# A change to a kernel

A Trainium2 kernel in Tile for eight cores. Each change is traced through the code before it is run; then its result is given, and at the end why.

## The inputs

From the reference program:

~~~python
D_MODEL = 1024
BATCH = 1
SEQ = 2048
DEPTH = 2
HEAD_DIM = 64
Q_HEADS = 8
KV_HEADS = 2
GROUP = Q_HEADS // KV_HEADS
ATTN_WIDTH = Q_HEADS * HEAD_DIM
KV_WIDTH = KV_HEADS * HEAD_DIM
WINDOW = 128
BLOCK = 128
POOL_WIDTH = D_MODEL - ATTN_WIDTH
POOL_WINDOWS = (2, 4, 8, 16)
POOL_GROUPS = len(POOL_WINDOWS)
POOL_GC = POOL_WIDTH // POOL_GROUPS
EVEN_IN = ATTN_WIDTH + 2 * KV_WIDTH + ATTN_WIDTH + POOL_WIDTH + POOL_WIDTH
EVEN_MIX = ATTN_WIDTH + POOL_WIDTH
CONV_WIDTH = D_MODEL
CONV_K = 31
ODD_IN = 3 * CONV_WIDTH
EPS = 1e-6
NEG = -1e30
N_EVEN = (DEPTH + 1) // 2
N_ODD = DEPTH // 2
kernel_name = "hybrid_swa_pool_conformer_sandwich"
_drawn_inputs = setup_float32
def setup_float32(seed: int = 0) -> dict:
    key = jax.random.key(0)
    ks = jax.random.split(key, 16)
    f32 = jnp.float32
    nrm = lambda k, shape, s: jax.random.normal(k, shape, f32) * s
    return {
        'x': nrm(ks[0], (BATCH, SEQ, D_MODEL), 1.0),
        'pre_norm': 1.0 + nrm(ks[1], (DEPTH, D_MODEL), 0.05),
        'post_norm': 1.0 + nrm(ks[2], (DEPTH, D_MODEL), 0.05),
        'a_w_in': nrm(ks[3], (N_EVEN, D_MODEL, EVEN_IN), D_MODEL ** -0.5),
        'a_sinks': nrm(ks[4], (N_EVEN, Q_HEADS), 0.5),
        'b_pool_w': nrm(ks[5], (N_EVEN, POOL_GROUPS, POOL_GC, POOL_GC), POOL_GC ** -0.5),
        'b_pool_scale': 1.0 + nrm(ks[6], (N_EVEN, POOL_WIDTH), 0.1),
        'ab_w_out': nrm(ks[7], (N_EVEN, EVEN_MIX, D_MODEL), EVEN_MIX ** -0.5),
        'c_w_in': nrm(ks[8], (N_ODD, D_MODEL, ODD_IN), D_MODEL ** -0.5),
        'c_dw_w': nrm(ks[9], (N_ODD, CONV_K, 1, CONV_WIDTH), CONV_K ** -0.5),
        'c_dw_b': nrm(ks[10], (N_ODD, CONV_WIDTH), 0.02),
        'c_ln_g': 1.0 + nrm(ks[11], (N_ODD, CONV_WIDTH), 0.05),
        'c_ln_b': nrm(ks[12], (N_ODD, CONV_WIDTH), 0.02),
        'c_w_out': nrm(ks[13], (N_ODD, CONV_WIDTH, D_MODEL), CONV_WIDTH ** -0.5),
    }
def setup_float32(seed=0):
    import zlib
    import numpy as np
    out = dict(_drawn_inputs(seed))
    spreads = {}
    factors = {'a_sinks': 4.598, 'c_ln_b': 4.863}
    for name, (base, spread) in spreads.items():
        noise = np.random.default_rng([zlib.crc32(name.encode()), seed]).standard_normal(out[name].shape)
        drawn = base * np.exp(spread * noise) if base else spread * noise
        out[name] = __import__('jax').numpy.asarray(drawn.astype(out[name].dtype))
    for name, factor in factors.items():
        out[name] = (out[name] * factor).astype(out[name].dtype)
    return out
def setup_inputs():
    return {k: jnp.asarray(v).astype(jnp.bfloat16) for k, v in setup_float32(0).items()}
~~~

## The kernel

This version passes the check below. Lines that stand in the diff are not repeated here, as marked.

~~~python
import numpy as np
import ml_dtypes
import concourse.bass as bass
import concourse.tile as tile
from concourse import mybir
BF = mybir.dt.bfloat16
F32 = mybir.dt.float32
AF = mybir.ActivationFunctionType
ALU = mybir.AluOpType
AX = mybir.AxisListType
D = 1024
EPS = 1e-6
NEG = -1e30
GROUPS = [list(range(8))]
def input_shard_spec():
    return {}
def _tables():
    bf = ml_dtypes.bfloat16
    ident = np.eye(128, dtype=np.float32)
    q = np.arange(128)[:, None]
    j = np.arange(128)[None, :]
    prev = (j > q)
    dist = np.where(prev, 128 + q - j, q - j).astype(np.float32)
# ... lines 24 to 33 stand in the diff
        percore[c, :, 0] = 1.0 if c > 0 else 0.0
        percore[c, :, 1] = 0.0 if c > 0 else 1.0
        for g, w in enumerate((2, 4, 8, 16)):
# ... lines 37 to 48 stand in the diff
    id_d = nc.inline_tensor(id_np, "k_idf")
# ... lines 50 to 55 stand in the diff
        ps = es.enter_context(tc.psum_pool(name="ps", bufs=8))
        wk = es.enter_context(tc.sbuf_pool(name="wk", bufs=2))
        dp = es.enter_context(tc.tile_pool(name="dp", bufs=1, space=bass.MemoryType.DRAM))
        s0 = ExitStack()
# ... lines 60 to 111 stand in the diff
        V.memset(onesf[:], 1.0)
        nhalf = wp.tile([128, 4], F32, name="nhalf")
        G.memset(nhalf[:], -0.5)
        def rstd_of(ss, n, name):
            r = wk.tile([128, 4], F32, name="rs_" + name, tag="rs" + name)
# ... lines 117 to 157 stand in the diff
        def wcols(w, lo):
            return lambda k: w[:, k, lo:lo + 128]
        def proj_heads(ps_ap, lo, g):
            for k in range(8):
                for b in range(2):
# ... lines 163 to 338 stand in the diff
                    T.matmul(cp[32 * gq:32 * gq + 32, :], cW[:, ct * 4 + gq, i, :], G4[:, ct * 4 + gq, i:i + 256],
# ... lines 340 to 345 stand in the diff
                for ct in range(8):
                    T.matmul(st[:, 2 * t + n:2 * t + n + 1], src[:, ct, t * 128:(t + 1) * 128], ones[:],
                             start=(ct == 0), stop=(ct == 7))
        stv = st[:].rearrange("p (t n) -> p n t", n=2)
        mu = wp.tile([128, 2], F32, name="mu")
        V.tensor_scalar(mu[:], stv[:, 0], 1.0 / D, None, ALU.mult)
        mu2 = wp.tile([128, 2], F32, name="mu2")
        V.tensor_tensor(mu2[:], mu[:], mu[:], ALU.mult)
        var = wp.tile([128, 2], F32, name="var")
        V.scalar_tensor_tensor(var[:], stv[:, 1], 1.0 / D, mu2[:], ALU.mult, ALU.subtract)
        rl = wp.tile([128, 2], F32, name="rl")
        G.tensor_scalar(rl[:], var[:], 0.0, EPS, ALU.max, ALU.add)
# ... lines 358 to 383 stand in the diff
            cc.wait_inc(cc.sems[0], inc, acquire=[ev])
        for rk in range(8):
            nc.sync.dma_start(out=out[0, rk * 256:(rk + 1) * 256, :].rearrange("(t p) d -> p t d", p=128),
                              in_=ev[:, rk, :].rearrange("p (t d) -> p t d", t=2))
~~~

## The check

Each version is built for the chip and then run in the instruction-level simulator with its race detector on. The run must end, and the outputs must be finite and agree with the reference within bounds. A version can fail by a data race, a semaphore race, a deadlock, NaN or inf, wrong values, a read of memory that it has not written, or a refusal by the build. The simulator fills memory that was never written with NaN and refuses most reads of bytes that still belong to an earlier tile. Tile gives a tile its slot at its first write; tiles of one tag take their slots in the order in which the code first writes them, while other ready work may be reordered; a deadlock over slots is found when the kernel is built.

## Change 1, to the kernel above

~~~diff
--- before.py
+++ after.py
@@ -24,10 +24,9 @@
     slopes = 2.0 ** (-8.0 * np.arange(1, 9) / 8)
     bias = np.stack([-s * dist for s in slopes], axis=1).reshape(128, 1024)
     lt = (q <= j).astype(np.float32)
-    ut = (q > j).astype(np.float32)
     m32 = np.tile(np.eye(32, dtype=np.float32), (4, 1))
-    cb = np.concatenate([ident, bias, np.tile(lt, (1, 4)), np.tile(ut, (1, 4)),
-                         prev.astype(np.float32) * NEG, m32], axis=1)
+    ca = np.concatenate([ident, m32], axis=1)
+    cb = np.concatenate([bias, np.tile(lt, (1, 4)), prev.astype(np.float32) * NEG], axis=1)
     pm = np.tile(prev, (1, 4)).astype(np.int16)
     percore = np.zeros((8, 128, 66), np.float32)
     for c in range(8):
@@ -37,12 +36,13 @@
             for t in range(16):
                 cnt = min(w, t + 1) if c == 0 else w
                 percore[c, :, 2 + g * 16 + t] = w / cnt
-    return cb.astype(bf), pm, percore, ident
+    return ca.astype(bf), cb.astype(bf), pm, percore, ident
 def kernel(tc, ins, outs):
     nc = tc.nc
     V, S, G, T = nc.vector, nc.scalar, nc.gpsimd, nc.tensor
     out = outs[0]
-    cb_np, pm_np, pc_np, id_np = _tables()
+    ca_np, cb_np, pm_np, pc_np, id_np = _tables()
+    ca_d = nc.inline_tensor(ca_np, "k_ca")
     cb_d = nc.inline_tensor(cb_np, "k_cb")
     pm_d = nc.inline_tensor(pm_np, "k_pm")
     pc_d = nc.inline_tensor(pc_np, "k_pc")
@@ -50,6 +50,7 @@
     NCB = cb_np.shape[1]
     x = ins["x"]
     pid = nc.partition_id()
+    pidg = G.partition_id()
     from contextlib import ExitStack
     with ExitStack() as es:
         wp = es.enter_context(tc.sbuf_pool(name="wp", bufs=1))
@@ -60,52 +61,57 @@
         l0 = s0.enter_context(tc.sbuf_pool(name="l0", bufs=1))
         def bank(shape, dt=F32):
             return ps.tile(shape, dt, name="bank", tag="bank")
+        wA = l0.tile([128, 8, 2304], BF, name="wA")
+        wO = l0.tile([128, 8, D], BF, name="wO")
         xs = l0.tile([128, 3, D], BF, name="xs")
-        nc.sync.dma_start(out=xs[:, 1:3, :], in_=x[0, bass.ds(pid * 256, 256), :].rearrange("(t p) d -> p t d", p=128))
+        ca = wp.tile([128, ca_np.shape[1]], BF, name="ca")
+        nc.scalar.dma_start(out=ca[:], in_=ca_d[:, :])
+        ident, m32 = ca[:, 0:128], ca[:, 128:160]
+        rowsA = l0.tile([16, 128], BF, name="rowsA")
+        nc.scalar.dma_start(out=rowsA[:], in_=ins["pre_norm"].rearrange("l (n p) -> (l n) p", p=128))
+        for t in (2, 1):
+            nc.sync.dma_start(out=xs[:, t, :], in_=x[0, bass.ds(pid * 256 + (t - 1) * 128, 128), :])
         nc.sync.dma_start(out=xs[:, 0, :], in_=x[0, bass.ds(((pid + 7) % 8) * 256 + 128, 128), :])
-        cb = wp.tile([128, NCB], BF, name="cb")
+        pc = wp.tile([128, 66], F32, name="pc")
+        nc.scalar.dma_start(out=pc[:], in_=pc_d[bass.ds(pid, 1), :, :].rearrange("o p f -> p (o f)"))
+        dww = wp.tile([31, D], BF, name="dww")
+        nc.scalar.dma_start(out=dww[:], in_=ins["c_dw_w"][0, :, 0, :])
+        cb = l0.tile([128, NCB], BF, name="cb")
         nc.scalar.dma_start(out=cb[:], in_=cb_d[:, :])
-        o = 0
-        ident = cb[:, o:o + 128]; o += 128
-        bias = cb[:, o:o + 1024]; o += 1024
-        ltm = cb[:, o:o + 512]; o += 512
-        utm = cb[:, o:o + 512]; o += 512
-        negp = cb[:, o:o + 128]; o += 128
-        m32 = cb[:, o:o + 32]; o += 32
+        bias = cb[:, 0:1024].rearrange("p (h j) -> p h j", h=8)
+        ltm = cb[:, 1024:1536]
+        negp = cb[:, 1536:1664]
         pmk = l0.tile([128, 512], mybir.dt.int16, name="pmk")
         nc.scalar.dma_start(out=pmk[:], in_=pm_d[:, :])
-        pc = wp.tile([128, 66], F32, name="pc")
-        nc.scalar.dma_start(out=pc[:], in_=pc_d[bass.ds(pid, 1), :, :].rearrange("o p f -> p (o f)"))
-        idf = wp.tile([128, 128], F32, name="idf")
-        nc.scalar.dma_start(out=idf[:], in_=id_d[:, :])
-        rows = l0.tile([44, 128], BF, name="rows")
-        r0 = 0
-        for src, n in ((ins["pre_norm"][0, :], 8), (ins["pre_norm"][1, :], 8), (ins["b_pool_scale"][0, :], 4),
-                       (ins["c_dw_b"][0, :], 8), (ins["c_ln_g"][0, :], 8), (ins["c_ln_b"][0, :], 8)):
-            nc.scalar.dma_start(out=rows[r0:r0 + n, :], in_=src.rearrange("(n p) -> n p", p=128))
-            r0 += n
-        dww = wp.tile([31, D], BF, name="dww")
-        nc.scalar.dma_start(out=dww[:], in_=ins["c_dw_w"][0, :, 0, :])
         sink = wp.tile([128, 8], BF, name="sink")
         nc.scalar.dma_start(out=sink[:], in_=ins["a_sinks"][0:1, :].partition_broadcast(128))
-        pgs = wp.tile([128, 2, D], BF, name="pgs")
-        wA = l0.tile([128, 8, 2304], BF, name="wA")
+        rowsB = l0.tile([28, 128], BF, name="rowsB")
+        r0 = 0
+        for src, n in ((ins["b_pool_scale"][0, :], 4), (ins["c_dw_b"][0, :], 8),
+                       (ins["c_ln_g"][0, :], 8), (ins["c_ln_b"][0, :], 8)):
+            nc.scalar.dma_start(out=rowsB[r0:r0 + n, :], in_=src.rearrange("(n p) -> n p", p=128))
+            r0 += n
         aw = ins["a_w_in"][0].rearrange("(k p) n -> p k n", p=128)
         for lo, hi in ((512, 768), (0, 512), (1280, 1792), (768, 1280), (1792, 2304)):
             nc.sync.dma_start(out=wA[:, :, lo:hi], in_=aw[:, :, lo:hi])
         pw = l0.tile([128, 4, 128], BF, name="pw")
         nc.sync.dma_start(out=pw[:], in_=ins["b_pool_w"][0].rearrange("g c d -> c g d"))
-        wO = l0.tile([128, 8, D], BF, name="wO")
         ow = ins["ab_w_out"][0]
         nc.sync.dma_start(out=wO[0:64, 0:4, :], in_=ow[0:256, :].rearrange("(k p) n -> p k n", p=64))
         nc.sync.dma_start(out=wO[64:128, 0:4, :], in_=ow[256:512, :].rearrange("(k p) n -> p k n", p=64))
         nc.sync.dma_start(out=wO[:, 4:8, :], in_=ow[512:1024, :].rearrange("(k p) n -> p k n", p=128))
+        pgs = wp.tile([128, 2, D], BF, name="pgs")
         for l in range(2):
             nc.sync.dma_start(out=pgs[:, l, :], in_=ins["post_norm"][l:l + 1, :].partition_broadcast(128))
-        wC = wp.tile([128, 8, 3072], BF, name="wC")
+        wab = wp.tile([128, 8, 2048], BF, name="wab")
+        wg = wp.tile([128, 8, 1024], BF, name="wg")
         cw = ins["c_w_in"][0].rearrange("(k p) n -> p k n", p=128)
-        for lo in (1024, 0, 1536, 512, 2048, 2560):
-            nc.sync.dma_start(out=wC[:, :, lo:lo + 512], in_=cw[:, :, lo:lo + 512])
+        for lo in (1024, 0, 1536, 512):
+            nc.sync.dma_start(out=wab[:, :, lo:lo + 512], in_=cw[:, :, lo:lo + 512])
+        nc.sync.dma_start(out=wg[:], in_=cw[:, :, 2048:3072])
+        idf = wp.tile([128, 128], F32, name="idf")
+        nc.sync.dma_start(out=idf[:], in_=id_d[:, :])
+        junk = wp.tile([128, D], BF, name="junk")
         ones = wp.tile([128, 1], BF, name="ones")
         V.memset(ones[:], 1.0)
         onesf = wp.tile([128, 128], F32, name="onesf")
@@ -117,41 +123,28 @@
             G.tensor_scalar(r[:, 0:n], ss, 1.0 / D, EPS, ALU.mult, ALU.add)
             G.tensor_tensor(r[:, 0:n], r[:, 0:n], nhalf[:, 0:n], ALU.pow)
             return r
-        vps = bank([128, 44], BF)
-        T.transpose(vps[:], rows[:], ident[0:44, 0:44])
-        vec = wp.tile([128, 44], F32, name="vec")
-        V.tensor_copy(vec[:], vps[:])
-        g0, g1, psc, dwb, lng, lnb = vec[:, 0:8], vec[:, 8:16], vec[:, 16:20], vec[:, 20:28], vec[:, 28:36], vec[:, 36:44]
-        sinkf = wp.tile([128, 8], F32, name="sinkf")
-        V.tensor_copy(sinkf[:], sink[:])
-        bias0 = l0.tile([128, 8, 128], BF, name="bias0")
-        V.scalar_tensor_tensor(bias0[:], negp.unsqueeze(1).broadcast_to([128, 8, 128]), pc[:, 1:2],
-                               bias.rearrange("p (h j) -> p h j", h=8), ALU.mult, ALU.add)
+        ms = es.enter_context(tc.manual_schedule(engines={mybir.EngineType.PE, mybir.EngineType.Activation,
+                                                          mybir.EngineType.DVE}))
+        vpa = bank([128, 16], BF)
+        T.transpose(vpa[:], rowsA[:], ident[0:16, 0:16])
+        pre = wp.tile([128, 16], F32, name="pre")
+        V.tensor_copy(pre[:], vpa[:])
+        g0, g1 = pre[:, 0:8], pre[:, 8:16]
+        def to_features(xn, gvec, dst, c0):
+            tp = bank([128, 8, 128], BF)
+            for k in range(8):
+                T.transpose(tp[:, k, :], xn[:, k * 128:(k + 1) * 128], ident)
+            V.tensor_tensor(dst[:, 0:5, c0:c0 + 128], tp[:, 0:5], gvec[:, 0:5].unsqueeze(2).broadcast_to([128, 5, 128]), ALU.mult)
+            for k in range(5, 8):
+                S.activation(dst[:, k, c0:c0 + 128], tp[:, k], AF.Copy, scale=gvec[:, k:k + 1])
         hT = l0.tile([128, 8, 384], BF, name="hT")
         ss0 = wp.tile([128, 3], F32, name="ss0")
-        for t in (1, 2, 0):
-            junk = wk.tile([128, D], BF, name="junk", tag="junk")
+        for t in (2, 1, 0):
             S.activation(junk[:], xs[:, t, :], AF.Square, accum_out=ss0[:, t:t + 1])
             r = rstd_of(ss0[:, t:t + 1], 1, "a")
             xn = wk.tile([128, D], BF, name="xn", tag="xn")
             V.tensor_scalar(xn[:], xs[:, t, :], r[:, 0:1], None, ALU.mult)
-            tp = bank([128, 8, 128], BF)
-            for k in range(8):
-                T.transpose(tp[:, k, :], xn[:, k * 128:(k + 1) * 128], ident)
-            V.tensor_tensor(hT[:, :, t * 128:(t + 1) * 128], tp[:], g0.unsqueeze(2).broadcast_to([128, 8, 128]), ALU.mult)
-        wtp = bank([128, 8, 32], BF)
-        for ct in range(8):
-            T.transpose(wtp[:, ct, 0:31], dww[:, ct * 128:(ct + 1) * 128], ident[0:31, 0:31])
-        wT = wp.tile([128, 8, 32], BF, name="wT")
-        V.memset(wT[:], 0.0)
-        V.tensor_scalar(wT[:, :, 0:31], wtp[:, :, 0:31], 0.5, None, ALU.mult)
-        wvp = bank([128, 4, 8, 8])
-        for gq in range(4):
-            for j in range(4):
-                T.matmul(wvp[32 * j:32 * j + 32, gq], ident[:, 32 * gq:32 * gq + 32], wT[:, :, 8 * j:8 * j + 8],
-                         start=True, stop=True)
-        wv = wp.tile([128, 8, 4, 8], BF, name="wv")
-        V.tensor_copy(wv[:], wvp[:].rearrange("p g c i -> p c g i"))
+            to_features(xn, g0, hT, t * 128)
         def proj(ps_ap, w, rhs, c0, n):
             for k in range(8):
                 T.matmul(ps_ap, w(k), rhs[:, k, c0:c0 + n], start=(k == 0), stop=(k == 7))
@@ -163,176 +156,290 @@
                     c = lo + 256 * b + 64 * g
                     T.matmul(ps_ap[64 * b:64 * b + 64], wA[:, k, c:c + 64], hT[:, k, 128:384],
                              start=(k == 0), stop=(k == 7))
+        vs = l0.tile([128, 3, 128], BF, name="vs")
+        vp = bank([128, 3, 128])
+        def vproj(t):
+            for k in range(8):
+                T.matmul(vp[:, t], hT[:, k, t * 128:(t + 1) * 128], wA[:, k, 640:768], start=(k == 0), stop=(k == 7))
+        vproj(2)
+        vproj(1)
+        qT = l0.tile([128, 4, 256], BF, name="qT")
         kT = l0.tile([128, 384], BF, name="kT")
         kp = bank([128, 384])
         proj(kp[:], wcols(wA, 512), hT, 0, 384)
         S.copy(kT[:], kp[:])
-        vs = l0.tile([128, 3, 128], BF, name="vs")
-        vp = bank([128, 3, 128])
-        for t in (1, 2, 0):
-            for k in range(8):
-                T.matmul(vp[:, t], hT[:, k, t * 128:(t + 1) * 128], wA[:, k, 640:768], start=(k == 0), stop=(k == 7))
-        V.tensor_copy(vs[:], vp[:])
-        qT = l0.tile([128, 4, 256], BF, name="qT")
-        for g in range(4):
-            qp = bank([128, 256])
-            proj_heads(qp[:], 0, g)
-            S.mul(qT[:, g], qp[:], 0.125)
+        vproj(0)
+        V.tensor_scalar(vs[:, 0], vp[:, 0], pc[:, 0:1], None, ALU.mult)
+        V.tensor_copy(vs[:, 1:3], vp[:, 1:3])
+        vd = l0.tile([128, 2, 128], BF, name="vd")
+        G.tensor_tensor(vd[:], vs[:, 1:3], vs[:, 0:2], ALU.subtract)
+        for gp in range(2):
+            qp = bank([128, 2, 256])
+            for e in range(2):
+                proj_heads(qp[:, e], 0, 2 * gp + e)
+            if gp == 0:
+                S.mul(qT[:, 0:2], qp[:], 0.125)
+            else:
+                V.tensor_scalar(qT[:, 2:4], qp[:], 0.125, None, ALU.mult)
+        vpb = bank([128, 28], BF)
+        T.transpose(vpb[:], rowsB[:], ident[0:28, 0:28])
+        vec = wp.tile([128, 28], F32, name="vec")
+        V.tensor_copy(vec[:], vpb[:])
+        psc, dwb, lng, lnb = vec[:, 0:4], vec[:, 4:12], vec[:, 12:20], vec[:, 20:28]
+        psh = wp.tile([128, 4], F32, name="psh")
+        V.tensor_scalar(psh[:], psc, 0.5, None, ALU.mult)
+        nsink = wp.tile([128, 8], F32, name="nsink")
+        V.tensor_scalar(nsink[:], sink[:], -1.0, None, ALU.mult)
+        bias0 = l0.tile([128, 8, 128], BF, name="bias0")
+        V.scalar_tensor_tensor(bias0[:], negp.unsqueeze(1).broadcast_to([128, 8, 128]), pc[:, 1:2],
+                               bias, ALU.mult, ALU.add)
+        def score_mm(qb):
+            bk = [[bank([128, 4, 128]), bank([128, 4, 128])] for kv in range(2)]
+            for g in range(4):
+                for n in range(2):
+                    for kv in range(2):
+                        r = slice(64 * kv, 64 * kv + 64)
+                        c0 = 128 + qb * 128 - 128 * n
+                        T.matmul(bk[kv][n][:, g], qT[r, g, qb * 128:qb * 128 + 128], kT[r, c0:c0 + 128], start=True, stop=True)
+            return bk
+        Ps = [l0.tile([128, 8, 128], BF, name="P%d" % i) for i in range(2)]
+        def sm_pv(bk, kv):
+            pv = wk.tile([128, 4, 128], F32, name="pv", tag="ptmp1")
+            S.copy(pv[:], bk[kv][1][:])
+            return pv
+        def sm_max(qb, kv, bk, pv):
+            h = slice(4 * kv, 4 * kv + 4)
+            cur = bk[kv][0]
+            mrg = wk.tile([128, 4, 128], F32, name="mrg", tag="ptmp0")
+            V.copy_predicated(cur[:], pmk[:].rearrange("p (g j) -> p g j", g=4), pv[:])
+            V.tensor_tensor(mrg[:], cur[:], bias0[:, h] if qb == 0 else bias[:, h], ALU.add)
+            nm = wk.tile([128, 4], F32, name="nm", tag="nm")
+            V.tensor_reduce(nm[:], mrg[:], AX.X, ALU.max)
+            V.scalar_tensor_tensor(nm[:], nm[:], -1.0, nsink[:, h], ALU.mult, ALU.min)
+            es_ = wk.tile([128, 4], F32, name="es", tag="es")
+            V.tensor_tensor(es_[:], nm[:], nsink[:, h], ALU.subtract)
+            return mrg, nm, es_
+        def sm_exp(qb, kv, st_):
+            mrg, nm, es_ = st_
+            sm = wk.tile([128, 4], F32, name="sm", tag="sm")
+            for g in range(4):
+                S.activation(Ps[qb][:, 4 * kv + g], mrg[:, g], AF.Exp, bias=nm[:, g:g + 1], accum_out=sm[:, g:g + 1])
+            S.activation(es_[:], es_[:], AF.Exp)
+            return sm
+        def sm_norm(qb, kv, st_, sm):
+            es_ = st_[2]
+            P = Ps[qb][:, 4 * kv:4 * kv + 4]
+            V.tensor_tensor(sm[:], sm[:], es_[:], ALU.add)
+            V.reciprocal(sm[:], sm[:])
+            for g in range(4):
+                V.tensor_scalar(P[:, g], P[:, g], sm[:, g:g + 1], 0.5, ALU.mult, ALU.mult)
         us = l0.tile([128, 4, 272], F32, name="us")
         sga = l0.tile([128, 4, 256], BF, name="sga")
         sgb = l0.tile([128, 4, 256], BF, name="sgb")
-        Pt = []
-        def attn_scores(qb):
-            mrg = wk.tile([128, 8, 128], F32, name="mrg", tag="mrg")
-            rmx = wk.tile([128, 8], F32, name="rmx", tag="rmx")
-            for kv in range(2):
-                r = slice(64 * kv, 64 * kv + 64)
-                cur, prv = bank([128, 4, 128]), bank([128, 4, 128])
-                for g in range(4):
-                    lq = qT[r, g, qb * 128:qb * 128 + 128]
-                    T.matmul(cur[:, g], lq, kT[r, 128 + qb * 128:256 + qb * 128], start=True, stop=True)
-                    T.matmul(prv[:, g], lq, kT[r, qb * 128:128 + qb * 128], start=True, stop=True)
-                pv = wk.tile([128, 4, 128], F32, name="pv", tag="pv")
-                S.copy(pv[:], prv[:])
-                V.copy_predicated(cur[:], pmk[:].rearrange("p (g j) -> p g j", g=4), pv[:])
-                bt = bias0[:, 4 * kv:4 * kv + 4] if qb == 0 else bias.rearrange("p (h j) -> p h j", h=8)[:, 4 * kv:4 * kv + 4]
-                V.tensor_tensor(mrg[:, 4 * kv:4 * kv + 4], cur[:], bt, ALU.add)
-                V.tensor_reduce(rmx[:, 4 * kv:4 * kv + 4], mrg[:, 4 * kv:4 * kv + 4], AX.X, ALU.max)
-            nm = wk.tile([128, 8], F32, name="nm", tag="nm")
-            V.tensor_tensor(nm[:], rmx[:], sinkf[:], ALU.max)
-            V.tensor_scalar(nm[:], nm[:], -1.0, None, ALU.mult)
-            es_ = wk.tile([128, 8], F32, name="es", tag="es")
-            V.tensor_tensor(es_[:], sinkf[:], nm[:], ALU.add)
-            S.activation(es_[:], es_[:], AF.Exp)
-            sm = wk.tile([128, 8], F32, name="sm", tag="sm")
-            P = wk.tile([128, 8, 128], BF, name="P", tag="P")
-            for h in range(8):
-                S.activation(P[:, h], mrg[:, h], AF.Exp, bias=nm[:, h:h + 1], accum_out=sm[:, h:h + 1])
-            V.tensor_tensor(sm[:], sm[:], es_[:], ALU.add)
-            V.reciprocal(sm[:], sm[:])
-            for h in range(8):
-                V.tensor_scalar(P[:, h], P[:, h], sm[:, h:h + 1], None, ALU.mult)
-            return P
         mixT = l0.tile([128, 8, 256], BF, name="mixT")
-        def attn_out(qb, P):
-            ya = bank([128, 4, 128])
-            for kv in range(2):
-                tp = bank([128, 4, 128], BF)
-                for g in range(4):
-                    T.transpose(tp[:, g], P[:, 4 * kv + g], ident)
-                pc_ = wk.tile([128, 512], BF, name="ptc", tag="ptc")
-                pp_ = wk.tile([128, 512], BF, name="ptp", tag="ptp")
-                pa_ = wk.tile([128, 512], BF, name="pta", tag="pta")
-                S.copy(pa_[:], tp[:].rearrange("p g j -> p (g j)"))
-                V.tensor_tensor(pc_[:], pa_[:], ltm, ALU.mult)
-                V.tensor_tensor(pp_[:], pa_[:], utm, ALU.mult)
-                yr = ya[64 * kv:64 * kv + 64].rearrange("p g j -> p (g j)")
-                T.matmul(yr, vs[:, qb + 1, 64 * kv:64 * kv + 64], pc_[:], start=True, stop=False)
-                T.matmul(yr, vs[:, qb, 64 * kv:64 * kv + 64], pp_[:], start=False, stop=True)
-            V.tensor_tensor(mixT[:, 0:4, qb * 128:(qb + 1) * 128], ya[:], sga[:, :, qb * 128:(qb + 1) * 128], ALU.mult)
-        for g in range(4):
+        pooled = l0.tile([128, 4, 256], BF, name="pooled")
+        def u_mm(g):
             up = bank([128, 272])
             proj(up[:], wcols(wA, 1280 + 128 * g), hT, 112, 272)
-            S.copy(us[:, g], up[:])
-        V.tensor_scalar(us[:, :, 0:16], us[:, :, 0:16], pc[:, 0:1], None, ALU.mult)
-        for g in range(4):
-            gp = bank([128, 256])
-            proj_heads(gp[:], 768, g)
-            S.activation(sga[:, g], gp[:], AF.Silu)
-        for g in range(4):
-            gp = bank([128, 256])
-            proj(gp[:], wcols(wA, 1792 + 128 * g), hT, 128, 256)
-            S.activation(sgb[:, g], gp[:], AF.Silu)
-        P0 = attn_scores(0)
-        P1 = attn_scores(1)
-        pooled = l0.tile([128, 4, 256], BF, name="pooled")
-        for g in range(4):
+            return up
+        def pool_sum(g):
+            G.tensor_scalar(us[:, g, 0:16], us[:, g, 0:16], pc[:, 0:1], None, ALU.mult)
             cur, w = us[:, g], 1
             for step in range(g + 1):
                 nx = wk.tile([128, 272], F32, name="pl", tag="pl%d" % (step % 2))
                 lo = 2 * w - 1
                 G.tensor_tensor(nx[:, lo:272], cur[:, lo:272], cur[:, lo - w:272 - w], ALU.add)
                 cur, w = nx, 2 * w
-            V.tensor_tensor(cur[:, 16:32], cur[:, 16:32], pc[:, 2 + 16 * g:18 + 16 * g], ALU.mult)
+            G.tensor_tensor(cur[:, 16:32], cur[:, 16:32], pc[:, 2 + 16 * g:18 + 16 * g], ALU.mult)
             V.scalar_tensor_tensor(pooled[:, g], cur[:, 16:272], 1.0 / w, us[:, g, 16:272], ALU.mult, ALU.subtract)
+        def gate_pair(lo, i, heads):
+            gp = bank([128, 2, 256])
+            for e in range(2):
+                if heads:
+                    proj_heads(gp[:, e], lo, 2 * i + e)
+                else:
+                    proj(gp[:, e], wcols(wA, lo + 128 * (2 * i + e)), hT, 128, 256)
+            return gp
+        def gate_ev(gp, dst, i):
+            th = wk.tile([128, 2, 256], BF, name="tg", tag="tg")
+            S.activation(th[:], gp[:], AF.Tanh, scale=0.5)
+            V.scalar_tensor_tensor(dst[:, 2 * i:2 * i + 2], th[:], 1.0, gp[:], ALU.add, ALU.mult)
+        cW = wp.tile([128, 32, 8, 32], BF, name="cW")
+        wT = l0.tile([128, 8, 32], BF, name="wT")
+        wv = l0.tile([128, 8, 4, 8], BF, name="wv")
+        def build_cw(ct):
+            G.tensor_tensor(cW[:, ct * 4:ct * 4 + 4].rearrange("p g i c -> p (g i) c"),
+                            m32.unsqueeze(1).broadcast_to([128, 32, 32]),
+                            wv[:, ct].rearrange("p g i -> p (g i)").unsqueeze(2).broadcast_to([128, 32, 32]), ALU.mult)
+        wtp = bank([128, 8, 32], BF)
+        for ct in range(8):
+            T.transpose(wtp[:, ct, 0:31], dww[:, ct * 128:(ct + 1) * 128], ident[0:31, 0:31])
+        V.memset(wT[:], 0.0)
+        V.tensor_scalar(wT[:, :, 0:31], wtp[:, :, 0:31], 0.5, None, ALU.mult)
+        wvp = bank([128, 4, 8, 8])
+        for gq in range(4):
+            for j in range(4):
+                T.matmul(wvp[32 * j:32 * j + 32, gq], ident[:, 32 * gq:32 * gq + 32], wT[:, :, 8 * j:8 * j + 8],
+                         start=True, stop=True)
+        V.tensor_copy(wv[:], wvp[:].rearrange("p g c i -> p c g i"))
+        build_cw(0)
+        build_cw(1)
+        b1 = score_mm(1)
+        pv = [sm_pv(b1, 0), sm_pv(b1, 1)]
+        up = [u_mm(0), u_mm(1)]
+        s10 = sm_max(1, 0, b1, pv[0])
+        S.copy(us[:, 0], up[0][:])
+        S.copy(us[:, 1], up[1][:])
+        e10 = sm_exp(1, 0, s10)
+        s11 = sm_max(1, 1, b1, pv[1])
+        pool_sum(0)
+        pool_sum(1)
+        b0 = score_mm(0)
+        p00 = sm_pv(b0, 0)
+        e11 = sm_exp(1, 1, s11)
+        up = [u_mm(2), u_mm(3)]
+        sm_norm(1, 0, s10, e10)
+        s00 = sm_max(0, 0, b0, p00)
+        p01 = sm_pv(b0, 1)
+        S.copy(us[:, 2], up[0][:])
+        S.copy(us[:, 3], up[1][:])
+        pool_sum(2)
+        pool_sum(3)
+        e00 = sm_exp(0, 0, s00)
+        sm_norm(1, 1, s11, e11)
+        s01 = sm_max(0, 1, b0, p01)
+        ga0 = gate_pair(768, 0, True)
+        e01 = sm_exp(0, 1, s01)
+        sm_norm(0, 0, s00, e00)
+        ga1 = gate_pair(768, 1, True)
+        gate_ev(ga0, sga, 0)
+        def att_tr(qb, kv):
+            tp = bank([128, 4, 128], BF)
+            for g in range(4):
+                T.transpose(tp[:, g], Ps[qb][:, 4 * kv + g], ident)
+            pa_ = wk.tile([128, 512], BF, name="pta", tag="pta")
+            S.copy(pa_[:], tp[:].rearrange("p g j -> p (g j)"))
+            pc_ = wk.tile([128, 512], BF, name="ptc", tag="ptc")
+            V.tensor_tensor(pc_[:], pa_[:], ltm, ALU.mult)
+            return pa_, pc_
+        def att_pv(qb, pts):
+            ya = bank([128, 4, 128])
+            for n, w in ((0, vs[:, qb]), (1, vd[:, qb])):
+                for kv in range(2):
+                    yr = ya[64 * kv:64 * kv + 64].rearrange("p g j -> p (g j)")
+                    T.matmul(yr, w[:, 64 * kv:64 * kv + 64], pts[kv][n][:], start=(n == 0), stop=(n == 1))
+            V.tensor_tensor(mixT[:, 0:4, qb * 128:(qb + 1) * 128], ya[:], sga[:, :, qb * 128:(qb + 1) * 128], ALU.mult)
+        t1 = [att_tr(1, 0), att_tr(1, 1)]
+        gate_ev(ga1, sga, 1)
+        gb0 = gate_pair(1792, 0, False)
+        sm_norm(0, 1, s01, e01)
+        att_pv(1, t1)
+        gb1 = gate_pair(1792, 1, False)
+        gate_ev(gb0, sgb, 0)
+        t0 = [att_tr(0, 0), att_tr(0, 1)]
+        gate_ev(gb1, sgb, 1)
+        for g in range(4):
             yp = bank([128, 256])
             T.matmul(yp[:], pw[:, g], pooled[:, g], start=True, stop=True)
-            V.scalar_tensor_tensor(mixT[:, 4 + g], yp[:], psc[:, g:g + 1], sgb[:, g], ALU.mult, ALU.mult)
-        attn_out(0, P0)
-        attn_out(1, P1)
-        def post(l, t, lhs, w, resid, dst):
+            V.scalar_tensor_tensor(mixT[:, 4 + g], yp[:], psh[:, g:g + 1], sgb[:, g], ALU.mult, ALU.mult)
+        for ct in range(2, 8):
+            build_cw(ct)
+        def out_mm(lhs, t, w):
             yp = [bank([128, 512]), bank([128, 512])]
             for n in range(2):
                 for k in range(8):
                     T.matmul(yp[n][:], lhs[:, k, t * 128:(t + 1) * 128], w[:, k, n * 512:(n + 1) * 512],
                              start=(k == 0), stop=(k == 7))
+            return yp
+        def post(l, yp, resid, dst):
             sq = wk.tile([128, 2], F32, name="sq", tag="sq")
+            tmp = [None, None]
             for n in range(2):
-                junk = wk.tile([128, 512], BF, name="junk2", tag="junk2")
-                S.activation(junk[:], yp[n][:], AF.Square, accum_out=sq[:, n:n + 1])
+                S.activation(junk[:, 0:512], yp[n][:], AF.Square, accum_out=sq[:, n:n + 1])
+                tmp[n] = wk.tile([128, 512], F32, name="ptmp", tag="ptmp%d" % n)
+                V.tensor_tensor(tmp[n][:], yp[n][:], pgs[:, l, n * 512:(n + 1) * 512], ALU.mult)
             G.tensor_tensor(sq[:, 0:1], sq[:, 0:1], sq[:, 1:2], ALU.add)
             r = rstd_of(sq[:, 0:1], 1, "p")
+            yield
             for n in range(2):
-                tmp = wk.tile([128, 512], F32, name="ptmp", tag="ptmp")
-                V.scalar_tensor_tensor(tmp[:], yp[n][:], r[:, 0:1], pgs[:, l, n * 512:(n + 1) * 512], ALU.mult, ALU.mult)
-                V.tensor_tensor(dst[:, n * 512:(n + 1) * 512], tmp[:], resid[:, n * 512:(n + 1) * 512], ALU.add)
+                V.scalar_tensor_tensor(dst[:, n * 512:(n + 1) * 512], tmp[n][:], r[:, 0:1],
+                                       resid[:, n * 512:(n + 1) * 512], ALU.mult, ALU.add)
         x1 = wp.tile([128, 2, D], F32, name="x1")
         h1T = wp.tile([128, 8, 256], BF, name="h1T")
-        ss1 = wp.tile([128, 2], F32, name="ss1")
-        for t in range(2):
-            post(0, t, mixT, wO, xs[:, t + 1], x1[:, t])
-            junk = wk.tile([128, D], BF, name="junk", tag="junk")
-            S.activation(junk[:], x1[:, t], AF.Square, accum_out=ss1[:, t:t + 1])
-            r = rstd_of(ss1[:, t:t + 1], 1, "b")
+        ss1 = wp.tile([128, 4], F32, name="ss1")
+        def boundary(t, yp):
+            yield from post(0, yp, xs[:, t + 1], x1[:, t])
+            for n in range(2):
+                S.activation(junk[:, 0:512], x1[:, t, n * 512:(n + 1) * 512], AF.Square,
+                             accum_out=ss1[:, 2 * t + n:2 * t + n + 1])
+            G.tensor_tensor(ss1[:, 2 * t:2 * t + 1], ss1[:, 2 * t:2 * t + 1], ss1[:, 2 * t + 1:2 * t + 2], ALU.add)
+            r = rstd_of(ss1[:, 2 * t:2 * t + 1], 1, "b")
+            yield
             xn = wk.tile([128, D], BF, name="xn", tag="xn")
-            V.tensor_scalar(xn[:], x1[:, t], r[:, 0:1], None, ALU.mult)
-            tp = bank([128, 8, 128], BF)
-            for k in range(8):
-                T.transpose(tp[:, k, :], xn[:, k * 128:(k + 1) * 128], ident)
-            V.tensor_tensor(h1T[:, :, t * 128:(t + 1) * 128], tp[:], g1.unsqueeze(2).broadcast_to([128, 8, 128]), ALU.mult)
+            V.tensor_scalar(xn[:, 0:512], x1[:, t, 0:512], r[:, 0:1], None, ALU.mult)
+            S.activation(xn[:, 512:1024], x1[:, t, 512:1024], AF.Copy, scale=r[:, 0:1])
+            yield
+            to_features(xn, g1, h1T, t * 128)
+        dum = wp.tile([128, 1], F32, name="dum")
+        S.activation(dum[:], onesf[:, 0:1], AF.Silu)
+        bB = boundary(1, out_mm(mixT, 1, wO))
+        next(bB)
+        att_pv(0, t0)
+        next(bB)
+        bA = boundary(0, out_mm(mixT, 0, wO))
+        next(bB)
+        for _ in bB:
+            pass
         s0.close()
         l1 = es.enter_context(tc.sbuf_pool(name="l1", bufs=1, reuse_waits="tile"))
         wD = l1.tile([128, 8, D], BF, name="wD")
         nc.sync.dma_start(out=wD[:], in_=ins["c_w_out"][0].rearrange("(k p) n -> p k n", p=128))
-        cW = l1.tile([128, 32, 8, 32], BF, name="cW")
-        for ct in range(8):
-            G.tensor_tensor(cW[:, ct * 4:ct * 4 + 4].rearrange("p g i c -> p (g i) c"),
-                            m32.unsqueeze(1).broadcast_to([128, 32, 32]),
-                            wv[:, ct].rearrange("p g i -> p (g i)").unsqueeze(2).broadcast_to([128, 32, 32]), ALU.mult)
         glu = l1.tile([128, 8, 296], BF, name="glu")
-        V.memset(glu[:, :, 288:296], 0.0)
-        for ct in range(8):
-            bp, ap = bank([128, 256]), bank([128, 256])
-            proj(bp[:], wcols(wC, 1024 + 128 * ct), h1T, 0, 256)
-            proj(ap[:], wcols(wC, 128 * ct), h1T, 0, 256)
-            th = wk.tile([128, 256], F32, name="th", tag="th")
-            S.activation(th[:], bp[:], AF.Tanh, scale=0.5)
-            V.scalar_tensor_tensor(glu[:, ct, 32:288], th[:], 1.0, ap[:], ALU.add, ALU.mult)
+        G.memset(glu[:, :, 288:296], 0.0)
+        def ab(ct, c0, n):
+            bk = bank([128, 2, n])
+            proj(bk[:, 0], wcols(wab, 1024 + 128 * ct), h1T, c0, n)
+            proj(bk[:, 1], wcols(wab, 128 * ct), h1T, c0, n)
+            th = wk.tile([128, n], BF, name="th", tag="th")
+            S.activation(th[:], bk[:, 0], AF.Tanh, scale=0.5)
+            V.scalar_tensor_tensor(glu[:, ct, 32 + c0:32 + c0 + n], th[:], 1.0, bk[:, 1], ALU.add, ALU.mult)
+        next(bA)
+        ab(0, 128, 128)
+        next(bA)
+        ab(1, 128, 128)
+        ab(2, 128, 128)
+        next(bA)
+        for ct in range(3, 8):
+            ab(ct, 128, 128)
+        for _ in bA:
+            pass
         snd = l1.tile([128, 8, 32], BF, name="snd")
-        V.tensor_copy(snd[:], glu[:, :, 256:288])
+        G.tensor_copy(snd[:], glu[:, :, 256:288])
         rcv = l1.tile([128, 8, 8, 32], BF, name="rcv")
         with tc.collective(replica_groups=GROUPS, shared_outs=[rcv[:]], sems=1) as cc:
             inc = cc.remote_dma_broadcast_einops(rcv[:].rearrange("p r c s -> p r (c s)"), snd[:].rearrange("p c s -> p (c s)"),
                                                  remote_sem=cc.sems[0], repeat="R p f -> S p R f")
             cc.wait_inc(cc.sems[0], inc, acquire=[rcv[:]])
-        pidv = V.partition_id()
-        V.tensor_scalar(glu[:, :, 0:32], rcv[:, bass.ds((pidv + 7) % 8, 1)].rearrange("p o c s -> p (o c) s"), pc[:, 0:1], None, ALU.mult)
+        G.tensor_scalar(glu[:, :, 0:32], rcv[:, bass.ds((pidg + 7) % 8, 1)].rearrange("p o c s -> p (o c) s"), pc[:, 0:1], None, ALU.mult)
         gd = dp.tile([D, 296], BF, name="gd")
         G4 = l1.tile([128, 32, 264], BF, name="G4")
-        gdr = gd[:].rearrange("(t g c) s -> c t g s", t=8, g=4)
-        for ct in range(8):
-            nc.sync.dma_start(out=gd[ct * 128:(ct + 1) * 128, :], in_=glu[:, ct, :])
+        gdr = gd[:].rearrange("(t g c) s -> c t g s", t=4, g=8)
+        for cp in range(4):
+            ab(2 * cp, 0, 128)
+            ab(2 * cp + 1, 0, 128)
+            nc.sync.dma_start(out=gd[cp * 256:(cp + 1) * 256, :].rearrange("(t p) s -> p t s", p=128),
+                              in_=glu[:, 2 * cp:2 * cp + 2, :])
             for j in range(4):
-                nc.sync.dma_start(out=G4[32 * j:32 * j + 32, ct * 4:ct * 4 + 4, 0:263],
-                                  in_=gdr[:, ct, :, 8 * j + 2:8 * j + 265])
+                nc.sync.dma_start(out=G4[32 * j:32 * j + 32, cp * 8:cp * 8 + 8, 0:263],
+                                  in_=gdr[:, cp, :, 8 * j + 2:8 * j + 265])
         sg = l1.tile([128, 8, 256], BF, name="sg")
-        for ct in range(8):
+        def gate(ct):
             gp = bank([128, 256])
-            proj(gp[:], wcols(wC, 2048 + 128 * ct), h1T, 0, 256)
+            proj(gp[:], wcols(wg, 128 * ct), h1T, 0, 256)
             S.activation(sg[:, ct], gp[:], AF.Silu)
         cf = l1.tile([128, 8, 256], BF, name="cf")
         csq = l1.tile([128, 8, 256], BF, name="csq")
-        for ct in range(8):
+        def conv(ct):
             cp = bank([128, 256])
             for i in range(8):
                 for gq in range(4):
@@ -340,6 +447,11 @@
                              start=(i == 0), stop=(i == 7))
             V.tensor_scalar(cf[:, ct], cp[:], dwb[:, ct:ct + 1], None, ALU.add)
             S.activation(csq[:, ct], cp[:], AF.Square, bias=dwb[:, ct:ct + 1])
+        for ct in range(3):
+            gate(ct)
+        for ct in range(8):
+            conv(ct)
+        gate(3)
         st = bank([128, 4])
         for t in range(2):
             for n, src in enumerate((cf, csq)):
@@ -358,26 +470,35 @@
         G.tensor_tensor(rl[:], rl[:], nhalf[:, 0:2], ALU.pow)
         nmr = wp.tile([128, 2], F32, name="nmr")
         V.scalar_tensor_tensor(nmr[:], mu[:], -1.0, rl[:], ALU.mult, ALU.mult)
-        RB = l1.tile([128, 2, 256], F32, name="RB")
+        gate(4)
+        gate(5)
+        RB = l1.tile([128, 2, 256], BF, name="RB")
         rbp = bank([128, 2, 256])
-        for t in range(2):
+        for t in (1, 0):
             for n, src in enumerate((rl, nmr)):
                 dg = wk.tile([128, 128], F32, name="dg", tag="dg")
                 V.tensor_scalar(dg[:], idf[:], src[:, t:t + 1], None, ALU.mult)
                 T.matmul(rbp[:, n, t * 128:(t + 1) * 128], onesf[:], dg[:], start=True, stop=True)
         S.copy(RB[:], rbp[:])
+        gate(6)
+        gate(7)
         yT = l1.tile([128, 8, 256], BF, name="yT")
-        for ct in range(8):
-            t1 = wk.tile([128, 256], F32, name="t1", tag="t1")
-            V.tensor_tensor(t1[:], cf[:, ct], RB[:, 0], ALU.mult)
-            V.tensor_tensor(t1[:], t1[:], RB[:, 1], ALU.add)
-            t2 = wk.tile([128, 256], BF, name="t2", tag="t2")
-            S.activation(t2[:], t1[:], AF.Silu, bias=lnb[:, ct:ct + 1], scale=lng[:, ct:ct + 1])
-            V.tensor_tensor(yT[:, ct], t2[:], sg[:, ct], ALU.mult)
+        for t in (1, 0):
+            c = slice(128 * t, 128 * t + 128)
+            for hf in range(2):
+                q4 = slice(4 * hf, 4 * hf + 4)
+                z = wk.tile([128, 4, 128], BF, name="z", tag="z")
+                V.tensor_tensor(z[:], cf[:, q4, c], RB[:, 0:1, c].broadcast_to([128, 4, 128]), ALU.mult)
+                V.tensor_tensor(z[:], z[:], RB[:, 1:2, c].broadcast_to([128, 4, 128]), ALU.add)
+                for e in range(4):
+                    ct = 4 * hf + e
+                    S.activation(z[:, e], z[:, e], AF.Silu, bias=lnb[:, ct:ct + 1], scale=lng[:, ct:ct + 1])
+                V.tensor_tensor(yT[:, q4, c], z[:], sg[:, q4, c], ALU.mult)
         ob = l1.tile([128, 2, D], BF, name="ob")
-        for t in range(2):
-            post(1, t, yT, wD, x1[:, t], ob[:, t])
-        ev = wC[:].rearrange("p k n -> p (k n)")[:, 0:16384].rearrange("p (r f) -> p r f", r=8)
+        for t in (1, 0):
+            for _ in post(1, out_mm(yT, t, wD), x1[:, t], ob[:, t]):
+                pass
+        ev = wab[:].rearrange("p k n -> p (k n)").rearrange("p (r f) -> p r f", r=8)
         with tc.collective(replica_groups=GROUPS, shared_outs=[ev], sems=1) as cc:
             inc = cc.remote_dma_broadcast_einops(ev, ob[:].rearrange("p t d -> p (t d)"), remote_sem=cc.sems[0],
                                                  repeat="R p f -> S p R f")
~~~

### Trace

1. Hunks in order.
 - `_tables`: `cb` splits into `ca` (ident, m32) and `cb` (bias, lt, negp); `utm` goes.
 - Setup: `pidg` is added. `wA`, `wO`, `xs` become the first tiles of `l0`, `cb` moves to `l0`, `rows` splits into `rowsA`/`rowsB`, `wC` splits into `wab`/`wg`, and `junk` becomes a single `wp` tile.
 - Prologue: `manual_schedule` covers PE, Activation and DVE, and `to_features` splits its evacuation between DVE and ACT.
 - Attention, pool and gates: `score_mm`, `sm_*`, `vd`, tanh gates, tags `ptmp0/1`, `tg`, `pta`, `ptc`. `cW` moves to `wp`.
 - Layer boundary: generators `bB` and `bA`; part of `bA` runs after `s0.close()`.
 - Layer 1: half-width `ab`, `gd`/`G4` in pairs, `RB` and `z` in bf16, `ev` over `wab`.

2. Attention algebra. The old sum was vs[qb+1]·(lt∘P) + vs[qb]·(ut∘P). The new one is vs[qb]·P + vd[qb]·(lt∘P), with `vd` = `vs[:, 1:3]` − `vs[:, 0:2]`. Since lt + ut = 1, they are equal. `att_pv` pairs n=0 with `pa_` and `vs`, n=1 with `pc_` and `vd`. The two `kv` halves occupy partitions 0-63 and 64-127, so neither `start` clears the other's bits: the Trainium skill's PSUM page puts the clear at bank × quadrant.

3. Factors. `(th+1)*gp` with tanh(x/2) is 2·silu(x). `sm_norm` multiplies P by 0.5, and `psh` is 0.5·psc, so both branches cancel the 2. `nm = min(-max, nsink)` and `es = nm - nsink` = nm + sink reproduce the old softmax shift. On core 0, `vs[:, 0]` is multiplied by 0, while bias0 already removes those keys. Values agree.

4. Can the fixed engine order deadlock on the eight banks? First writes, numbered: vpa 1, tp 2-4, vp 5, kp 6, qp 7-8, vpb 9, wtp 10, wvp 11, b1 12-15, up 16-17, b0 18-21, up 22-23, ga0 24, ga1 25. Bank 15 has a slot at the latest once 7 and all before it are free, 7 being read by `S.mul` earlier. Bank 20 has a slot at the latest once 12 is free, whose last reader is in `sm_max(1,0)`; 21 once 13 is, read in `sm_max(1,1)`. Both are written above `b0 = score_mm(0)`. Banks 22-23 have slots at the latest once 14-15 are free too, copied by `sm_pv`.
 Onward, each with a slot at the latest once the named ones and all before them are free: att_tr 26-27 by 18-19 (read in s00, s01); gb0 28; ya 29; gb1 30; att_tr 31-32 by 23 and 24 (after `gate_ev(ga0)`); yp 33-36 by 25-28, gb0 having been read by `gate_ev(gb0, sgb, 0)`; out_mm 37-38; ya 39; out_mm 40-41; tp 42. Every releasing reader stands earlier in the code, so no cycle forms.

5. Layer 1 banks: ab(0) 43, ab(1), ab(2) 44-45, ab(3..7) 46-50, `bA` tp 51. Banks 48 and 49 have slots at the latest once 40 and 41, the `bA` projections, are free; their Square and multiply run in the first `next(bA)`, ahead of ab(0). Bank 50 has one at the latest once 42 is free too, finished before close. This holds too.

6. Two-slot `wk` tags. Third `es` (s00) needs s10's, released by `sm_norm(1,0)`, one line above. Third `sm` (e00) needs the same norm. s01's `es` and e01's `sm` need `sm_norm(1,1)`, also above. `ptmp1` for p00 needs b1's first `pv`, read by s10. `pta`/`ptc` for `t0` need `att_pv(1, t1)`, earlier. Closed.

7. Space is near the limit, so bytes per partition, tiles padded to 32. `wp`: ca 320, pc 288, dww 2048, sink 32, pgs 4096, wab 32768, wg 16384, idf 512, junk 2048, onesf 512, cW 16384, x1 8192, h1T 4096, small ones 576: 88256. `l0`: wA 36864, wO 16384, xs 6144, rows 512, cb 3328, pmk 1024, pw 1024, hT 6144, vs/kT/vd 2048, qT 2048, bias0 2048, P 4096, us 4352, sga/sgb 4096, mixT 4096, pooled 2048, wT/wv 1024: 97280. `wk`: xn 4096, ptmp 8192, pl 4352, tg/pta/ptc 6144, th 512, dg 1024, z 2048, small 448: 26816. Total 212352 against about 208 KiB. It fits with about 500 bytes left; `l1` at 68128 is smaller than `l0`.

8. Does `bA` read a closed pool? `post(0, yp, xs[:, t + 1], x1[:, t])` for t=0 reads `xs` in the second `next(bA)`, after `s0.close()`. Offsets in `l0`: xs 53248-59392. In `l1`: wD 0-16384, glu to 21120, snd to 21632, rcv to 25728, G4 to 42624, sg to 46720, cf to 50816, csq to 54912, then RB and yT. The first overlap is `csq`, written in `conv(0)`. That follows G4, glu's low half and h1T[0:128], which come from x1[:, 0], itself the result of the `xs` read. Data dependence orders it, and the bytes still hold x. Whether the builder objects to naming a tile after its pool closes is not printed.

9. Bank sharing between engines: `to_features` reads one `tp` from DVE and ACT, and `post` reads `yp[n]` from both. The PSUM page makes concurrent reads a collision, but these are tracked same-tile accesses, which Tile serializes by bank. `ab`'s second `start` clears bits only after the first group has finished, and no add follows there.

10. Engine rules: `G` touches vd, us, snd, glu, rcv and cW, all SBUF, never PSUM. No new DVE op takes two PSUM inputs. Writers before reads: `G4` index cp*8+g equals ct*4+gq, and glu 0:32, 32:160, 160:288 and 288:296 are all written before the DMA to `gd`. `ev` is 8·2048 = 16384 elements, exactly `wab`.

11. Forecast: no certain fault was found. The riskiest access is `xs` in `bA` after close, closed by the chain through h1T to `csq`; the narrow space total is second. A pass is expected, with the builder's view of the late `xs` read as the main doubt.

Verdict before the run: it passes the check (chance of passing: 72 in 100).

### Result

The version deadlocked.

~~~text
concourse.bass_interp.DeadlockException: Deadlock detected!
Core 0, ins I-851, BassTilePoolBoundary (release boundary of pool l0) from kernel.py::393 deadlocked waiting for instruction I-891, InstTensorScalarPtr from kernel.py::365 to complete in instruction I-851
Core 0, ins I-851, BassTilePoolBoundary (release boundary of pool l0) from kernel.py::393 deadlocked waiting for instruction I-890, InstTensorScalarPtr from kernel.py::365 to complete in instruction I-851
Core 0, ins I-851, BassTilePoolBoundary (release boundary of pool l0) from kernel.py::393 deadlocked waiting for instruction I-1783, BassTileRelease from test.py::544 to start in instruction I-851
Core 0, ins I-852, BassTilePoolBoundary (alloc boundary of pool l1) from kernel.py::394 deadlocked waiting for instruction I-851, BassTilePoolBoundary (release boundary of pool l0) from kernel.py::393 to start in instruction I-852
Core 0, ins I-856, InstDMACopy from kernel.py::396 deadlocked waiting for instruction I-852, BassTilePoolBoundary (alloc boundary of pool l1) from kernel.py::394 to complete in instruction I-856
Core 0, ins I-858, InstMemset from kernel.py::398 deadlocked waiting for instruction I-852, BassTilePoolBoundary (alloc boundary of pool l1) from kernel.py::394 to complete in instruction I-858
Core 0, ins I-889, InstTensorScalarPtr from kernel.py::405 deadlocked waiting for instruction I-852, BassTilePoolBoundary (alloc boundary of pool l1) from kernel.py::394 to complete in instruction I-889
Core 0, ins I-890, InstTensorScalarPtr from kernel.py::365 deadlocked waiting for instruction I-889, InstTensorScalarPtr from kernel.py::405 to start in instruction I-890
Core 0, ins I-891, InstTensorScalarPtr from kernels/tile_own_5651
~~~

## Trying a fix

The release boundary of `l0` (I-851, line 393) waits for I-890 and I-891 (line 365), the two `V.scalar_tensor_tensor` writes of `dst` in `post`. In the second `next(bA)` they read `xs`, which the change resumes after `s0.close()`. DVE is in `manual_schedule`, so they stand behind I-889 (line 405), the `glu` write of `ab(0, 128, 128)`. I-889 needs `l1`, whose alloc boundary I-852 waits for I-851: a cycle. Step 8 relied on data order and missed the pool boundary. The message is cut at I-891. The repair must leave no `l0` reader behind an `l1` writer. After the close `bA` names only `xs` from `l0`; its projections have read `mixT` and `wO` already. Placing `xs` in `wp` keeps the new interleaving, which resuming `bA` earlier would give up.

~~~diff
--- before.py
+++ after.py
@@ -64,5 +64,5 @@
         wA = l0.tile([128, 8, 2304], BF, name="wA")
         wO = l0.tile([128, 8, D], BF, name="wO")
-        xs = l0.tile([128, 3, D], BF, name="xs")
+        xs = wp.tile([128, 3, D], BF, name="xs")
         ca = wp.tile([128, ca_np.shape[1]], BF, name="ca")
         nc.scalar.dma_start(out=ca[:], in_=ca_d[:, :])
~~~

With `xs` in `wp`, every remaining `l0` accessor stands above `s0.close()`, so I-851 can finish before `ab(0)` is reached. Space stays level: `wp` grows by 6144 to 94400, `l0` shrinks to 91136 and still exceeds `l1` at 68128, so the total remains 212352 bytes of about 208 KiB. No tag or bank count changes. The cut message may hide another fault, and races or values of this large rewrite have not yet been judged. Chance of passing: 80 in 100.

The patched version passed the check.

The run confirms that placing `xs` in `wp` cures the fault; on a chip the patched version was not run. It keeps the interleaving and the fixed engine order, and gives up only the reuse of 6144 bytes per partition by `l1`. No other late reader of `l0` is printed. The forecast's "`l1` at 68128" is false: the tiles sum to 64128, still below 91136. The pass does not prove any single hunk alone.

## Why change 1 failed

The rule comes from the message: an instruction that allocates in `l1` waits for the whole release boundary of `l0`, and that boundary waits for every reader of `l0`, even one emitted after the close. Whether the bytes of the two tiles, `glu` and `xs`, overlap plays no part here. With DVE in `manual_schedule`, the late reader cannot be moved forward. Before the change, the loop over `post(0, t, ...)` ran wholly above `s0.close()`, so no reader of `xs` stood behind a write to `l1`. The failing version is not built, so nothing of it reaches a chip.

On a chip. The build stops while the instructions are being ordered, so no program exists and nothing reaches a chip.

The trace in hindsight. Step 8 went wrong. It found the late read of `xs` but asked only whether bytes are overwritten, placing the first overlap at `csq`, and let the tile offsets decide who waits. The printed order was enough to raise the doubt: `bA`'s `xs` read comes after `ab(0, 128, 128)` on DVE, and `ab` writes `glu`, a tile of the pool that takes the place of `l0`. Steps 4 to 6 tested banks and tags for cycles, but no step tested the pool boundary with the same fixed order.

Step 11 therefore named the right access and closed it with a data chain that says nothing about the wait.

Step 7's sum of 97280 for `l0` includes `xs` at 6144. Moving it to `wp` leaves `wp` + `l0` + `wk` unchanged, and the patched version fits. Step 7's 68128 for `l1` is wrong: step 8's own offsets end at 54912 for `csq`, and `RB`, `yT` and `ob` add 1024, 4096 and 4096. The slip is harmless, since either figure is below `l0`. The pass bears out steps 4 to 6 in that no second deadlock showed over banks or tags.

To carry over. When code emitted after a pool's close still uses that pool's tiles, as a pending generator can, list every such use and check that nothing it waits for, through data or through the fixed order of an engine, needs the pool opened in its place.
